# A change to a kernel

A Trainium2 kernel in Tile for eight cores. Each change is traced through the code before it is run; then its result is given, and at the end why.

## The inputs

From the reference program:

~~~python
D_MODEL = 1024
BATCH = 1
SEQ = 512
DEPTH = 1
N_HEADS_A = D_MODEL // 128
HEAD_DIM_A = 64
A_QK_WIDTH = N_HEADS_A * 2 * HEAD_DIM_A
A_V_WIDTH = N_HEADS_A * 2 * HEAD_DIM_A
N_HEADS_B = D_MODEL // 128
DK_B = 128
DV_B = 128
B_QK_WIDTH = N_HEADS_B * DK_B
B_V_WIDTH = N_HEADS_B * DV_B
CONV_B = 4
CHUNK_B = 64
N_BRANCH = 2
D_FF = ((8 * D_MODEL // 3 + 127) // 128) * 128
CONV_FF = 3
D_PLE = 256
N_BUCKETS = 32
MAX_DISTANCE = 128
Q_BLOCK = 128
EPS = 1e-6
NEG_INF = -1e30
SPLITS = (A_QK_WIDTH, A_QK_WIDTH, A_V_WIDTH, B_QK_WIDTH, B_QK_WIDTH, B_V_WIDTH, B_V_WIDTH, N_HEADS_B, N_HEADS_B, N_BRANCH * D_MODEL)
D_IN = sum(SPLITS)
kernel_name = "hybrid_diffattn_gdn_convffn_block"
~~~

The reference program's inputs, by name, type and shape, before any split over the cores:

~~~text
x: bfloat16 [1, 512, 1024]
p: bfloat16 [1, 1, 512, 256]
w_in: bfloat16 [1, 1024, 9232]
attn_norm: bfloat16 [1, 1024]
qnorm_a: bfloat16 [1, 64]
knorm_a: bfloat16 [1, 64]
lam_a: bfloat16 [1, 4, 64]
subln_a: bfloat16 [1, 128]
rel_bias: bfloat16 [32, 8]
conv_b: bfloat16 [1, 4, 3072]
a_log_b: bfloat16 [1, 8]
dt_bias_b: bfloat16 [1, 8]
onorm_b: bfloat16 [1, 128]
w_br_a: bfloat16 [1, 1024, 1024]
w_br_b: bfloat16 [1, 1024, 1024]
w_out: bfloat16 [1, 1024, 1024]
ffn_norm: bfloat16 [1, 1024]
w_up: bfloat16 [1, 1024, 5632]
conv_ff: bfloat16 [1, 3, 5632]
conv_ff_bias: bfloat16 [1, 5632]
w_down: bfloat16 [1, 2816, 1024]
ple_norm: bfloat16 [1, 1024]
w_ple_gate: bfloat16 [1, 1024, 1024]
w_ple_proj: bfloat16 [1, 256, 1024]
~~~

## The kernel

This version passes the check below. Parts that the changes do not touch are left out, as marked.

~~~python
import contextlib
import numpy as np
import concourse.bass as bass
from concourse import mybir
F32 = mybir.dt.float32
F16 = mybir.dt.float16
BF = mybir.dt.bfloat16
AF = mybir.ActivationFunctionType
ALU = mybir.AluOpType
AX = mybir.AxisListType
GROUPS = [list(range(8))]
EPS = 1e-6
LAM_INIT = 0.2
FT = [(0, 128), (128, 128), (256, 96)]
LNEXP = "natural_log_exp_and_others"
def input_shard_spec():
    ax = ("core_a", "core_b", "hbm")
    return {"p": (None, None, ax, None), "w_down": (None, ax, None)}
def _rel_onehot():
    n = np.arange(-127, 513)
    nf = np.maximum(n, 1).astype(np.float32)
    large = 16 + (np.log(nf / np.float32(16)) / np.float32(np.log(8.0)) * np.float32(16)).astype(np.int32)
    b = np.where(n < 16, n, np.minimum(large, 31))
    oh = np.zeros((33, 640), np.float32)
    for c, (nn, bb) in enumerate(zip(n, b)):
        if nn < 0:
            oh[32, c] = -1e30
        else:
            oh[bb, c] = 1.0
    return oh[:, ::-1].copy()
def kernel(tc, ins, outs):
    nc = tc.nc
    V, S, G, SP = nc.vector, nc.scalar, nc.gpsimd, nc.sync
    w_in = ins["w_in"][0]
    pid = nc.partition_id()
# ... lines 36 to 47 left out
    oh_d = nc.inline_tensor(_rel_onehot(), name="oh_d")
    class Chain:
        on = False
        prev = None
        def _run(self, fn, a, k):
            m = fn(*a, **k)
            if self.on and self.prev is not None:
                after(m, self.prev)
            self.prev = m
            return m
        def matmul(self, *a, **k):
            return self._run(nc.tensor.matmul, a, k)
        def transpose(self, *a, **k):
            return self._run(nc.tensor.transpose, a, k)
    T = Chain()
    def after(later, earlier, sync=False):
        cls = mybir.DependencyClass.Sync if sync else mybir.DependencyClass.NoSync
        tc.add_manual_dep(later.ins, earlier.ins.name, mybir.DependencyInfo(cls, mybir.DependencyReason.DATA), reason="order")
    with contextlib.ExitStack() as es:
        const = es.enter_context(tc.sbuf_pool(name="const", bufs=1))
        wts = es.enter_context(tc.sbuf_pool(name="wts", bufs=1))
        mid = es.enter_context(tc.sbuf_pool(name="mid", bufs=1))
# ... lines 70 to 74 left out
        def PS(tag, name, dt=F32, cols=512):
            return ps.tile([128, cols], dt, tag=tag, bufs={"mm": 3, "tp": 1, "g": 4}[tag], name=name)
        def W(shape, dt, name, tag=None, bufs=None, pool=None):
            kw = {}
            if tag:
                kw["tag"] = tag
            if bufs:
                kw["bufs"] = bufs
            return (pool or cur[0]).tile(shape, dt, name=name, **kw)
        oh = const.tile([33, 640], BF, name="oh")
        G.dma_start(out=oh[:], in_=oh_d[:, :])
        rb = const.tile([33, 1], BF, name="rb")
        V.memset(rb[:], 1.0)
        xs = early.tile([128, 4, 1024], BF, name="xs", tag="xs", bufs=1)
        xsrc = ins["x"][0].rearrange("(i p) c -> p i c", p=128)
        ca = const.tile([128, 128], F16, name="ca")
        rows = const.tile([32, 128], BF, name="rows")
        V.memset(rows[:], 0.0)
        SP.dma_start(out=xs[:, 0, :], in_=xsrc[:, 0, :])
        S.dma_start(out=xs[:, 1, :], in_=xsrc[:, 1, :])
        SP.dma_start(out=xs[:, 2, :], in_=xsrc[:, 2, :])
        S.dma_start(out=xs[:, 3, :], in_=xsrc[:, 3, :])
        SP.dma_start(out=ca[:], in_=ca_d[:, :])
        S.dma_start(out=rows[0:8, :], in_=ins["attn_norm"][0].rearrange("(k c) -> k c", c=128))
        G.dma_start(out=rb[0:32, :], in_=ins["rel_bias"][:, bass.ds(pid, 1)], allow_slow_non_contiguous=True)
        rowsc = const.tile([32, 128], BF, name="rowsc")
        V.memset(rowsc[:], 0.0)
        cbr = ins["conv_b"][0].rearrange("j (s c) -> j s c", s=3)
        for s_ in (1, 0, 2):
            G.dma_start(out=rowsc[4 * s_:4 + 4 * s_, :], in_=cbr[:, s_, bass.ds(pid * 128, 128)])
        w_in_r = w_in.rearrange("(k p) c -> p k c", p=128)
        wblk = {}
        def load_wblk(nm, base):
            t = wsm.tile([128, 8, 128], BF, name="w_" + nm, tag="w_" + nm, bufs=1)
            SP.dma_start(out=t[:], in_=w_in_r[:, :, bass.ds(pid * 128 + base, 128)])
            wblk[nm] = t
        wba = early.tile([128, 8, 2], BF, name="wba")
        for j in range(2):
            SP.dma_start(out=wba[:, :, j:j + 1], in_=w_in_r[:, :, bass.ds(pid + (7168 + 8 * j), 1)], allow_slow_non_contiguous=True)
        load_wblk("k", 4096)
        ad = const.tile([128, 2], BF, name="ad")
        cb = const.tile([128, 3 * 128 + 8 * 64], F16, name="cb")
        SP.dma_start(out=cb[:], in_=cb_d[:, :])
        load_wblk("q", 3072)
        rows2 = const.tile([32, 128], BF, name="rows2")
        V.memset(rows2[:], 0.0)
        for r_, nm in ((0, "qnorm_a"), (1, "knorm_a")):
            for j in range(2):
                SP.dma_start(out=rows2[r_:r_ + 1, j * 64:(j + 1) * 64], in_=ins[nm][0:1, :])
        load_wblk("qa", 0)
        SP.dma_start(out=rows2[2:3, :], in_=ins["subln_a"][0:1, :])
        SP.dma_start(out=rows2[3:4, :], in_=ins["onorm_b"][0:1, :])
        load_wblk("ka", 1024)
        SP.dma_start(out=rows2[8:16, :], in_=ins["ffn_norm"][0].rearrange("(k c) -> k c", c=128))
        SP.dma_start(out=rows2[16:24, :], in_=ins["ple_norm"][0].rearrange("(k c) -> k c", c=128))
        load_wblk("v", 5120)
        lamb = const.tile([128, 4, 64], BF, name="lamb")
        SP.dma_start(out=lamb[:].rearrange("p a b -> p (a b)"), in_=ins["lam_a"].rearrange("o a b -> o (a b)").to_broadcast([128, 256]))
        cfr = const.tile([4, 2, 352], BF, name="cfr")
        cfsrc = ins["conv_ff"][0].rearrange("j (g c) -> j g c", g=2)
# ... lines 135 to 138 left out
        x_my = wts.tile([128, 512], BF, name="x_my")
        wgl = []
        def load_wgl(hh, **kw):
            t = early.tile([128, 2, 2048], BF, name="wgl%d" % hh, **kw)
            SP.dma_start(out=t[:], in_=w_in_r[:, 2 * hh:2 * hh + 2, 7184:9232])
            wgl.append(t)
        for hh in range(3):
            load_wgl(hh)
        def load_full(nm, kt=8, later=None, **kw):
            t = wts.tile([128, kt, 1024], BF, name="wf_" + nm, **(dict(kw, bufs=1) if kw else {}))
            src = ins[nm][0].rearrange("(k p) c -> p k c", p=128)
            for hh in range(kt // 2):
                d_ = SP.dma_start(out=t[:, 2 * hh:2 * hh + 2, :], in_=src[:, 2 * hh:2 * hh + 2, :])
                if later is not None:
                    after(d_, later, sync=True)
            return t
        wz = const.tile([128, 512], BF, name="wz")
        V.memset(wz[:], 0.0)
        def warm(n, first=None):
            pz_ = PS("tp", "warm")
            for q_ in range(n):
                m_ = T.matmul(pz_[:], lhsT=wz[:, 0:128], rhs=wz[:], start=True, stop=True)
                if q_ == 0 and first is not None:
                    after(m_, first)
            return m_
        w_last = warm(18)
        id16 = ca[:]
        um16, flip16, pair16 = (cb[:, k * 128:(k + 1) * 128] for k in range(3))
        st64, idc = cb[:, 384:448], cb[:, 448:512]
        lv64 = [cb[:, 512 + k * 64:576 + k * 64] for k in range(6)]
        epst = const.tile([128, 1], F32, name="epst")
        V.memset(epst[:], EPS)
        idb = const.tile([128, 128], BF, name="idb")
        V.tensor_copy(idb[:], id16)
        tpv = PS("tp", "tpv", BF, 32)
        T.transpose(tpv[:], rows[:], idb[0:32, 0:32])
        cols = const.tile([128, 8], F32, name="cols")
        g_attn = lambda k: cols[:, k:k + 1]
# ... lines 177 to 182 left out
        for i in range(4):
            if i % 2 == 0:
                S.activation(junk[:], xs[:, i, :], AF.Square, accum_out=ssx[:, i:i + 1])
            else:
                V.scalar_tensor_tensor(junkv[:], xs[:, i, :], 1.0, xs[:, i, :], ALU.mult, ALU.mult, accum_out=ssx[:, i:i + 1])
        S.activation(rsx[:], ssx[:], AF.Ln, bias=epst[:], scale=1.0 / 1024)
        rsx_done = S.activation(rsx[:], rsx[:], AF.Exp, scale=-0.5)
        for i in range(4):
            dg_last = V.tensor_scalar(dg[:, i, :], id16, rsx[:, i:i + 1], None, ALU.mult)
        after(V.tensor_copy(cols[:], tpv[:, 0:8]), dg_last)
        hT = wsm.tile([128, 8, 512], F16, name="hT", tag="hT", bufs=1)
        for k in range(8):
            pt = PS("g" if k < 4 else "mm" if k < 7 else "tp", "pt")
            for i in range(4):
                pt_m = T.matmul(pt[:, i * 128:(i + 1) * 128], lhsT=xs[:, i, k * 128:(k + 1) * 128], rhs=dg[:, i, :], start=True, stop=True)
            if k % 2:
                hT_act = S.activation(hT[:, k, :], pt[:], AF.Copy, scale=g_attn(k))
            else:
                hT_last = V.tensor_scalar(hT[:, k, :], pt[:], g_attn(k), None, ALU.mult)
        G.dma_start(out=ad[:, 0:1], in_=ins["a_log_b"][0:1, bass.ds(pid, 1)].to_broadcast([128, 1]))
        G.dma_start(out=ad[:, 1:2], in_=ins["dt_bias_b"][0:1, bass.ds(pid, 1)].to_broadcast([128, 1]))
        flipb = const.tile([128, 128], BF, name="flipb")
        G.tensor_copy(flipb[:], flip16)
        id32 = const.tile([128, 128], F32, name="id32")
        G.tensor_copy(id32[:], id16)
        mneg = const.tile([128, 128], F16, name="mneg")
        G.tensor_scalar(mneg[:], um16, -1.0, 30000.0, ALU.add, ALU.mult)
        um32 = const.tile([128, 128], F32, name="um32")
        G.tensor_copy(um32[:], um16)
        pair32 = const.tile([128, 128], F32, name="pair32")
        G.tensor_copy(pair32[:], pair16)
        ones32 = const.tile([128, 128], F32, name="ones32")
        G.memset(ones32[:], 1.0)
        ones_b = const.tile([128, 128], BF, name="ones_b")
        G.memset(ones_b[:], 1.0)
        half_b = const.tile([128, 128], BF, name="half_b")
        G.memset(half_b[:], 0.0)
        for j in range(2):
            G.memset(half_b[j * 64:(j + 1) * 64, j * 64:(j + 1) * 64], 1.0)
        tpc = PS("tp", "tpc", BF, 32)
        T.transpose(tpc[:], rowsc[:], idb[0:32, 0:32])
        colc = const.tile([128, 12], F32, name="colc")
        after(V.tensor_copy(colc[:], tpc[:, 0:12]), hT_last)
        dgc = W([128, 12, 128], F16, "dgc")
        for m in (4, 5, 6, 7):
            dgck = V.tensor_scalar(dgc[:, m, :], id16, colc[:, m:m + 1], None, ALU.mult)
        for m in (0, 1, 2, 3, 8, 9, 10, 11):
            dgc_last = G.tensor_scalar(dgc[:, m, :], id16, colc[:, m:m + 1], 1.0, ALU.mult, ALU.mult)
        load_wgl(3, tag="xs", bufs=1)
        wpp = load_full("w_ple_proj", 2)
        p_my = wts.tile([64, 256], BF, name="p_my")
        SP.dma_start(out=p_my[:], in_=ins["p"][0, 0])
        wbra = load_full("w_br_a", tag="wpg")
        wbrb = load_full("w_br_b")
        for h in range(2):
            SP.dma_start(out=x_my[h * 64:(h + 1) * 64, :], in_=ins["x"][0, bass.ds(pid * 64, 64), h * 512:(h + 1) * 512])
        wout = load_full("w_out")
        def proj(nm, later=None):
            pp = PS("mm", "pp_" + nm)
            for k in range(8):
                m_ = T.matmul(pp[:], lhsT=wblk[nm][:, k, :], rhs=hT[:, k, :], start=(k == 0), stop=(k == 7))
                if later is not None and k == 0:
                    after(m_, later)
            return pp
        def gproj(nm, every=2):
            pp = PS("mm", "pp_" + nm)
            for k in range(8):
                T.matmul(pp[:], lhsT=wblk[nm][:, k, :], rhs=hT[:, k, :], start=(k == 0), stop=(k == 7))
                if k % every == every - 1:
                    yield
            return pp
        def conv(nm, s_, tag, later=None):
            pp = proj(nm, later)
            xp = W([128, 516], F16, "xp", tag="xp", bufs=2)
            V.memset(xp[:, 0:4], 0.0)
            V.tensor_copy(xp[:, 4:516], pp[:])
            pc = PS(tag, "pc_" + nm)
            for j in range(4):
                T.matmul(pc[:], lhsT=dgc[:, s_ * 4 + j, :], rhs=xp[:, 1 + j:513 + j], start=(j == 0), stop=(j == 3))
            return pc
        def sigmoid(src, nm, tag="sge", bufs=2, pool=None, later=None):
            e = W([128, 512], F32, nm, tag=tag, bufs=bufs, pool=pool)
            e0 = S.activation(e[:], src, AF.Exp, scale=-1.0)
            if later is not None:
                after(e0, later)
            S.activation(e[:], e[:], AF.Ln, bias=1.0)
            S.activation(e[:], e[:], AF.Exp, scale=-1.0)
            return e
        T.on = True
        def f_q1():
            nonlocal xpq
            ppq = yield from gproj("q", 1)
            xpq = W([128, 516], F16, "xp", tag="xp", bufs=2)
            G.memset(xpq[:, 0:4], 0.0)
            after(S.copy(xpq[:, 4:516], ppq[:]), rk_last)
        xpq = rk_last = None
        it_q = f_q1()
        pba = PS("g", "pba")
        ppk = PS("mm", "pp_k")
        for k in range(8):
            T.matmul(ppk[:], lhsT=wblk["k"][:, k, :], rhs=hT[:, k, :], start=(k == 0), stop=(k == 7))
            for i in range(4):
                T.matmul(pba[:, i * 2:i * 2 + 2], lhsT=hT[:, k, i * 128:(i + 1) * 128], rhs=wba[:, k, :], start=(k == 0 and i == 0), stop=(k == 7), skip_group_check=True)
        kn = W([128, 512], F16, "kn")
        xpk = W([128, 516], F16, "xp", tag="xp", bufs=2)
        G.memset(xpk[:, 0:4], 0.0)
        next(it_q)
        pbv = pba[:, 0:8].rearrange("p (i j) -> p j i", j=2)
        adf = W([128, 2], F32, "adf")
        after(V.tensor_copy(adf[:], ad[:]), hT_last)
        nea = W([128, 1], F32, "nea")
        after(S.activation(nea[:], adf[:, 0:1], AF.Exp), hT_act)
        beta = W([128, 4], F32, "beta")
        beta_e = S.activation(beta[:], pbv[:, 0, :], AF.Exp, scale=-1.0)
        ya = W([128, 4], F32, "ya")
        yb = W([128, 4], F32, "yb")
        pcks = []
        for h in range(2):
            xpk_last = V.tensor_copy(xpk[:, 4 + h * 256:260 + h * 256], ppk[:, h * 256:(h + 1) * 256])
            if h == 0:
                after(xpk_last, dgck)
                ya_ = V.tensor_scalar(ya[:], pbv[:, 1, :], adf[:, 1:2], None, ALU.add)
                after(ya_, xpk_last)
            else:
                after(xpk_last, ya_)
            pck = PS("g", "pck")
            for j in range(4):
                pck_last = T.matmul(pck[:, 0:256], lhsT=dgc[:, 4 + j, :], rhs=xpk[:, 1 + j + h * 256:257 + j + h * 256], start=(j == 0), stop=(j == 3))
            pcks.append(pck)
            next(it_q)
        ops = [beta_e]
        def act(*a, **k):
            m_ = S.activation(*a, **k)
            after(m_, ops[-1])
            ops.append(m_)
        act(yb[:], ya[:], AF.Abs)
        act(yb[:], yb[:], AF.Exp, scale=-1.0)
        act(yb[:], yb[:], AF.Ln, bias=1.0)
        V.tensor_scalar(beta[:], beta[:], 1.0, None, ALU.add)
        V.reciprocal(beta[:], beta[:])
        beta16 = W([128, 4], F16, "beta16")
        V.tensor_copy(beta16[:], beta[:])
        brow = PS("g", "brow")
        for hb in range(2):
            for c in range(4):
                T.matmul(brow[hb * 64:hb * 64 + 64, c * 64:c * 64 + 64], lhsT=beta16[:, c:c + 1].to_broadcast([128, 64]), rhs=id16[:, hb * 64:hb * 64 + 64], start=True, stop=True)
        for c in range(4):
            T.matmul(brow[0:64, 256 + c * 64:320 + c * 64], lhsT=beta16[:, c:c + 1].to_broadcast([128, 64]), rhs=id16[:, 64:128], start=True, stop=True)
        growm = PS("mm", "growm")
        for i in range(4):
            T.matmul(growm[:, i * 128:(i + 1) * 128], lhsT=id16, rhs=mneg[:], start=(i == 0), stop=False, skip_group_check=True)
        V.scalar_tensor_tensor(ya[:], ya[:], 0.0, yb[:], ALU.max, ALU.add)
        gg = W([128, 4], F32, "gg")
        V.tensor_scalar(gg[:], ya[:], nea[:], -1.0, ALU.mult, ALU.mult)
        T.matmul(pba[:, 16:20], lhsT=um32[:], rhs=gg[:], start=True, stop=True, skip_group_check=True)
        T.matmul(pba[:, 20:24], lhsT=ones32[:], rhs=gg[:], start=True, stop=True, skip_group_check=True)
        gcol = W([128, 8], F32, "gcol")
        ngcol = W([128, 4], F32, "ngcol")
        V.tensor_scalar(ngcol[:], pba[:, 16:20], -1.0, None, ALU.mult)
        for i in range(4):
            T.matmul(growm[:, i * 128:(i + 1) * 128], lhsT=gg[:, i:i + 1].to_broadcast([128, 128]), rhs=um32[:], start=False, stop=True, skip_group_check=True)
        V.tensor_copy(gcol[:], pba[:, 16:24])
        bm = W([128, 4, 64], F32, "bm")
        V.tensor_mul(bm[:], brow[:, 0:256].rearrange("p (a b) -> p a b", a=4), st64.unsqueeze(1).to_broadcast([128, 4, 64]))
        E16 = W([128, 4, 128], F16, "E16", tag="t3", bufs=1)
        sgks, aks, sqks, rks = [[W([128, 256], dt, nm, tag=nm, bufs=2) for _ in range(2)] for dt, nm in ((F32, "sgk"), (F32, "ak"), (BF, "sqk"), (F32, "rk"))]
        for h in range(2):
            act(sgks[h][:], pcks[h][:, 0:256], AF.Exp, scale=-1.0)
            act(sgks[h][:], sgks[h][:], AF.Ln, bias=1.0)
            act(sgks[h][:], sgks[h][:], AF.Exp, scale=-1.0)
            V.tensor_mul(aks[h][:], pcks[h][:, 0:256], sgks[h][:])
        for h in range(2):
            act(sqks[h][:], aks[h][:], AF.Square)
            if h == 0:
                for i in range(4):
                    act(E16[:, i, :], growm[:, i * 128:(i + 1) * 128], AF.Exp, bias=ngcol[:, i:i + 1])
        next(it_q)
        next(it_q)
        pnk = PS("tp", "pnk")
        for h in range(2):
            T.matmul(pnk[:, h * 256:(h + 1) * 256], lhsT=ones_b[:], rhs=sqks[h][:], start=True, stop=True)
            act(rks[h][:], pnk[:, h * 256:(h + 1) * 256], AF.Ln, bias=epst[:])
            act(rks[h][:], rks[h][:], AF.Exp, scale=-0.5)
            if h == 0:
                next(it_q)
        rk_last = ops[-1]
        while next(it_q, 0) is None:
            pass
        Ebc = W([128, 4, 64], F32, "Ebc")
        Eb0 = W([128, 4, 64], F32, "Eb0")
        V.tensor_mul(kn[:, 0:256], aks[0][:], rks[0][:])
        for hb in range(2):
            ph = slice(hb * 64, hb * 64 + 64)
            V.tensor_mul(Ebc[ph], E16[ph, :, ph], bm[ph])
        V.tensor_mul(Eb0[:], Ebc[:], lv64[0].unsqueeze(1).to_broadcast([128, 4, 64]))
        kn_last = V.tensor_mul(kn[:, 256:512], aks[1][:], rks[1][:])
        ng = 2
        HB = [slice(0, 64), slice(64, 128)]
        Bt = [[None] * 6 for _ in range(ng)]
        Tm, U = [None] * ng, [None] * ng
        idr = idc.unsqueeze(1).to_broadcast([128, 2, 64])
        fl = lambda t: t[:].rearrange("p a b -> p (a b)")
        Lts, Bx, KKs = [], [], []
        Uf = W([128, 4, 128], F16, "Uf")
        G.memset(Uf[:], 0.0)
        for g in range(ng):
            KK = PS("g", "KK")
            for c2 in range(2):
# ... lines 391 to 394 left out
                T.matmul(KK[0:64, 128 + c2 * 64:192 + c2 * 64], lhsT=kn[:, c * 128:c * 128 + 64], rhs=kn[:, c * 128 + 64:c * 128 + 128], start=True, stop=True)
            KKs.append(KK)
        for g in range(ng):
            Bt[g][0] = W([128, 2, 64], F16, "Bt0_%d" % g)
            V.tensor_mul(Bt[g][0][:], KKs[g][:, 0:128].rearrange("p (a b) -> p a b", a=2), Eb0[:, 2 * g:2 * g + 2, :])
        for g in range(ng):
            Lt = W([128, 2, 64], F16, "Lt%d" % g)
            V.tensor_mul(Lt[:], KKs[g][:, 0:128].rearrange("p (a b) -> p a b", a=2), Ebc[:, 2 * g:2 * g + 2, :])
            Lts.append(Lt)
        kx = W([64, ng, 128], F32, "kx")
        for g in range(ng):
            S.copy(kx[:, g, :], KKs[g][0:64, 128:256])
        def mk_bt(l):
            for g in range(ng):
                Bt[g][l] = W([128, 2, 64], F16, "Bt%d_%d" % (l, g))
                G.tensor_mul(Bt[g][l][:], Lts[g][:], lv64[l].unsqueeze(1).to_broadcast([128, 2, 64]))
        def blocks():
            for c2 in range(2):
                for hb in range(2):
                    yield c2, HB[hb], slice(c2 * 64, c2 * 64 + 64)
        for g in range(ng):
            pT = PS("g", "pT0")
            for c2, ph, sl in blocks():
                T.matmul(pT[ph, sl], lhsT=Bt[g][0][ph, c2, :], rhs=id16[ph, ph], start=True, stop=True)
            U[g] = W([128, 2, 64], F16, "U", tag="U%d" % g, bufs=2)
            V.tensor_sub(U[g][:], idr, Bt[g][0][:])
            Tm[g] = W([128, 2, 64], F16, "Tm", tag="Tm%d" % g, bufs=2)
            V.tensor_sub(Tm[g][:], idr, pT[:, 0:128].rearrange("p (a b) -> p a b", a=2))
        for l in range(1, 6):
            mk_bt(l)
        Ebx = W([64, 4, 64], F32, "Ebx")
        V.tensor_mul(Ebx[:], brow[0:64, 256:512].rearrange("p (a b) -> p a b", a=4), E16[0:64, :, 64:128])
        for g in range(ng):
            bx = W([64, 2, 64], F16, "Bx%d" % g)
            G.tensor_mul(bx[:], kx[:, g, :].rearrange("p (a b) -> p a b", a=2), Ebx[:, 2 * g:2 * g + 2, :])
            Bx.append(bx)
        raws = {}
        def f_raw(nm):
            pp = yield from gproj(nm)
            r_ = W([128, 512], F32, "raw_" + nm)
            (V.tensor_copy if nm == "qa" else S.copy)(r_[:], pp[:])
            sq = W([128, 512], BF, "sq_" + nm)
            G.tensor_mul(sq[:], r_[:], r_[:])
            raws[nm] = (r_, sq)
        def level(l, n1, n2):
# ... lines 440 to 448 left out
            for g in range(ng):
# ... lines 450 to 459 left out
                un = W([128, 2, 64], F16, "U", tag="U%d" % g, bufs=2)
                S.copy(fl(un), pTU[:, 128:256])
                U[g] = un
            fill(n2)
        def level_x():
            pZs, zns = [], []
            for g in range(ng):
# ... lines 467 to 470 left out
                zn = W([128, 2, 64], F16, "zn", tag="Pn%d" % g, bufs=2)
                V.tensor_scalar(zn[64:128].rearrange("p a b -> p (a b)"), pZ[64:128, 0:128], -1.0, None, ALU.mult)
                zns.append(zn)
            fill(1)
# ... lines 475 to 480 left out
                V.tensor_copy(Uf[0:64, 2 * g:2 * g + 2, 64:128], pZ[0:64, 256:384].rearrange("p (a b) -> p a b", a=2))
        def exchange(pairs, **kw):
            with tc.collective(replica_groups=GROUPS, shared_outs=[d for d, _ in pairs], sems=len(pairs)) as cc:
                for (dst, src), r in zip(pairs, cc.sems):
                    inc = cc.remote_dma_broadcast_einops(dst, src, remote_sem=r, **kw)
                    cc.wait_inc(r, inc, acquire=[dst])
        Bfull = W([128, 512], BF, "Bfull")
        def f_rel():
            rvs = W([1, 640], BF, "rvs")
            for a0, a1 in ((0, 512), (512, 640)):
                prv = PS("tp", "prv")
                T.matmul(prv[0:1, 0:a1 - a0], lhsT=rb[:], rhs=oh[:, a0:a1], start=True, stop=True)
                after(S.copy(rvs[:, a0:a1], prv[0:1, 0:a1 - a0]), rk_last)
            rv = rvs[0:1, 1:513]
            G.dma_start(out=Bfull[:], in_=bass.AP(tensor=rv.tensor, offset=rv.offset, ap=[list(rv.ap[0]), [1, 128], [1, 512]]))
        def f_small():
            nonlocal cols2, gq, neglam
            tpv2 = PS("tp", "tpv2", BF, 32)
            T.transpose(tpv2[:], rows2[:], idb[0:32, 0:32])
            cols2 = const.tile([128, 32], F32, name="cols2")
            V.tensor_copy(cols2[:], tpv2[:])
            V.tensor_scalar(cols2[:, 24:32], cols2[:, 16:24], 1.0 / 64, None, ALU.mult)
            gq = const.tile([128, 4], F32, name="gq")
            V.tensor_scalar(gq[:, 0:1], cols2[:, 0:1], 0.125, None, ALU.mult)
            V.tensor_copy(gq[:, 1:2], cols2[:, 1:2])
            V.tensor_scalar(gq[:, 2:3], cols2[:, 2:3], 1.0 - LAM_INIT, None, ALU.mult)
            nl = W([128, 2], F32, "nl")
            lp = W([128, 2, 64], F32, "lp")
            lv4 = lamb[:].rearrange("p (a b) c -> p a b c", b=2)
            after(V.tensor_mul(lp[:], lv4[:, :, 0, :], lv4[:, :, 1, :]), kn_last)
            V.tensor_reduce(nl[:], lp[:], AX.X, ALU.add)
            S.activation(nl[:], nl[:], AF.Exp)
            neglam = W([128, 1], F32, "neglam")
            V.tensor_sub(neglam[:], nl[:, 1:2], nl[:, 0:1])
            V.tensor_scalar(neglam[:], neglam[:], -LAM_INIT, None, ALU.add)
        cols2 = gq = neglam = None
        def f_q():
            nonlocal qs, sqq
            pcq = PS("mm", "pc_q")
            for j in range(4):
                T.matmul(pcq[:], lhsT=dgc[:, j, :], rhs=xpq[:, 1 + j:513 + j], start=(j == 0), stop=(j == 3))
                if j == 1:
                    yield
            sgq = sigmoid(pcq[:], "sgq", later=rk_last)
            qs = W([128, 512], F16, "qs")
            V.tensor_mul(qs[:], pcq[:], sgq[:])
            sqq = W([128, 512], BF, "sqq")
            S.activation(sqq[:], qs[:], AF.Square, scale=0.128)
        def f_v():
            nonlocal act_v
            pp = yield from gproj("v")
            xp = W([128, 516], F16, "xp", tag="xp", bufs=2)
            G.memset(xp[:, 0:4], 0.0)
            S.copy(xp[:, 4:516], pp[:])
            pcv = PS("mm", "pc_v")
            for j in range(4):
                T.matmul(pcv[:], lhsT=dgc[:, 8 + j, :], rhs=xp[:, 1 + j:513 + j], start=(j == 0), stop=(j == 3))
                if j % 2:
                    yield
            sgv = sigmoid(pcv[:], "sgv")
            act_v = W([128, 512], F16, "act_v")
            V.tensor_mul(act_v[:], pcv[:], sgv[:])
        def f_z():
            nonlocal siluz
            pz = yield from gproj("z")
            sz = sigmoid(pz[:], "sz")
            siluz = W([128, 512], F16, "siluz")
            V.scalar_tensor_tensor(siluz[:], pz[:], cols2[:, 3:4], sz[:], ALU.mult, ALU.mult)
        def f_cols():
            nonlocal egr, beg, kdc, el, qg
            grow = PS("mm", "grow")
            for i in range(4):
                T.matmul(grow[:, i * 128:(i + 1) * 128], lhsT=gg[:, i:i + 1].to_broadcast([128, 128]), rhs=um32[:], start=True, stop=True)
            egr = W([128, 512], F16, "egr")
            S.activation(egr[:], grow[:], AF.Exp)
            egc = W([128, 4], F32, "egc")
            after(S.activation(egc[:], gcol[:, 0:4], AF.Exp), rk_last)
            beg = W([128, 4], F32, "beg")
            V.tensor_mul(beg[:], beta[:], egc[:])
            kdc = W([128, 4], F32, "kdc")
            V.tensor_sub(kdc[:], gcol[:, 4:8], gcol[:, 0:4])
            after(S.activation(kdc[:], kdc[:], AF.Exp), rk_last)
            qg = W([128, 512], F16, "qg")
            G.tensor_mul(qg[:], qs[:], egr[:])
            el = W([128, 4], F32, "el")
            after(S.activation(el[:], gcol[:, 4:8], AF.Exp), rk_last)
        def f_aT():
            nonlocal aT
            QK = PS("mm", "QK")
            for i in range(4):
                sl = slice(i * 128, (i + 1) * 128)
                T.matmul(QK[:, sl], lhsT=kn[:, sl], rhs=qs[:, sl], start=True, stop=True)
            aT = W([128, 512], F16, "aT", tag="t2", bufs=1)
            V.tensor_mul(aT[:], QK[:], E16[:].rearrange("p a b -> p (a b)"))
        def f_tk():
            nonlocal kbeg, kdec
            tk = PS("tp", "tk", F16)
            for i in range(4):
                sl = slice(i * 128, (i + 1) * 128)
                T.transpose(tk[:, sl], kn[:, sl], id16)
            kbeg = W([128, 4, 128], F16, "kbeg")
            kdec = W([128, 4, 128], F16, "kdec")
            V.tensor_mul(kbeg[:], tk[:].rearrange("p (a b) -> p a b", a=4), beg[:].unsqueeze(2).to_broadcast([128, 4, 128]))
            for i in range(4):
                S.activation(kdec[:, i, :], tk[:, i * 128:(i + 1) * 128], AF.Copy, scale=kdc[:, i:i + 1])
        def f_tv():
            nonlocal vb_
            tv = PS("tp", "tv", F16)
            for i in range(4):
                sl = slice(i * 128, (i + 1) * 128)
                T.transpose(tv[:, sl], act_v[:, sl], id16)
            vb_ = W([128, 4, 128], F16, "vb_", tag="t3", bufs=1)
            V.tensor_mul(vb_[:], tv[:].rearrange("p (a b) -> p a b", a=4), beta[:].unsqueeze(2).to_broadcast([128, 4, 128]))
        qs = sqq = qg = act_v = siluz = egr = beg = kdc = el = aT = kbeg = kdec = vb_ = None
        qk = {}
        def f_qk(nm, gi):
            raw, sq = raws[nm]
            pn = PS("mm", "pn_" + nm)
            T.matmul(pn[:], lhsT=half_b[:], rhs=sq[:], start=True, stop=True)
            rn = W([128, 512], F32, "rn_" + nm, tag="rn", bufs=2)
            S.activation(rn[:], pn[:], AF.Ln, bias=epst[:], scale=1.0 / 64)
            S.activation(rn[:], rn[:], AF.Exp, scale=-0.5)
            t = W([128, 512], F16, nm + "n")
            V.scalar_tensor_tensor(t[:], raw[:], gq[:, gi:gi + 1], rn[:], ALU.mult, ALU.mult)
            qk[nm] = t
        va = W([128, 4, 128], F16, "va")
        def f_va():
            pva = PS("mm", "pva")
            for i in range(4):
                for k in range(8):
                    T.matmul(pva[:, i * 128:(i + 1) * 128], lhsT=hT[:, k, i * 128:(i + 1) * 128], rhs=wblk["va"][:, k, :], start=(k == 0), stop=(k == 7))
                yield
            S.copy(va[:].rearrange("p a b -> p (a b)"), pva[:])
# ... lines 614 to 655 left out
        def f_oa():
            nonlocal oaR
            to = PS("tp", "to", F16)
            for qi in range(4):
                T.transpose(to[:, qi * 128:(qi + 1) * 128], oan[:, qi, :], id16)
            oaT = W([128, 512], F16, "oaT", pool=mid)
            V.tensor_scalar(oaT[:], to[:], gq[:, 2:3], None, ALU.mult)
            oaR = W([128, 8, 64], F16, "oaR", pool=mid)
            exchange([(oaR[:], oaT[:].rearrange("p (s f) -> p s f", s=8))], rearrange="R p S f -> S p R f")
# ... lines 665 to 667 left out
        def f_gate(br):
            pgt = PS("mm", "pgt")
            for k in range(8):
                for h in range(2):
                    T.matmul(pgt[h * 64:(h + 1) * 64, :], lhsT=hmy[:, k, :], rhs=wgl[k // 2][:, k % 2, br * 1024 + h * 512:br * 1024 + (h + 1) * 512], start=(k == 0), stop=(k == 7))
                yield
            gates[br] = sigmoid(pgt[:], "gt%d" % br, tag="gt%d" % br, bufs=1, pool=mid)
        ple = W([128, 512], F32, "ple", pool=mid)
        cff = const.tile([128, 24], F32, name="cff")
        def f_ple():
            tpp = PS("tp", "tpp", BF, 128)
            for d in range(2):
                T.transpose(tpp[:, d * 64:(d + 1) * 64], p_my[:, d * 128:(d + 1) * 128], idb[0:64, 0:64])
            pT_ = W([128, 2, 64], BF, "pT_")
            V.tensor_copy(pT_[:].rearrange("p a b -> p (a b)"), tpp[:])
            pple = PS("mm", "pple")
            for d in range(2):
                for h in range(2):
                    T.matmul(pple[h * 64:(h + 1) * 64, :], lhsT=pT_[:, d, :], rhs=wpp[:, d, h * 512:(h + 1) * 512], start=(d == 0), stop=(d == 1))
            S.copy(ple[:], pple[:])
            tcf = PS("tp", "tcf", BF, 64)
            for g_ in range(2):
                for m, (f0, fn) in enumerate(FT):
                    c0 = (g_ * 3 + m) * 4
                    T.transpose(tcf[0:fn, c0:c0 + 4], cfr[:, g_, f0:f0 + fn], idb[0:4, 0:4])
            G.memset(cff[:], 0.0)
            for m, (f0, fn) in enumerate(FT):
# ... lines 695 to 697 left out
        def call(fn, *a):
            r = fn(*a)
            if r is not None:
                yield from r
        done = set()
        def fills():
            for item in ((f_v,), (f_q,), (f_cols,), (f_raw, "qa"), (f_tk,), (f_rel,), (f_small,), (f_aT,), (f_tv,), (f_raw, "ka"), (f_z,),
                         (f_qk, "qa", 0), (f_qk, "ka", 1), (f_va,), (f_A, 0), (f_A, 1), (f_B, 0), (f_A, 2), (f_B, 1), (f_A, 3), (f_B, 2),
                         (f_gate, 1), (f_B, 3), (f_gate, 0), (f_oa,), (f_ple,)):
                yield from call(*item)
                done.add(item[0])
                yield
        it = fills()
        def fill(n):
            for _ in range(n):
                next(it, None)
        def fill_to(fn):
            while fn not in done:
                next(it)
        for l in range(1, 6):
            level(l, 1, 2)
        level_x()
        fill_to(f_tv)
        after(G.tensor_copy(hmy[:], hT[:, :, bass.ds(pid * 64, 64)]), dgc_last)
        wupr = ins["w_up"][0].rearrange("(k p) (g c) -> p k g c", p=128, g=2)
        wups = []
        for k, nm in enumerate(("k", "q", "qa", "ka", "va", "v", "z")):
            t = wsm.tile([128, 2, 352], BF, name="wup%d" % k, tag="w_" + nm, bufs=1)
            SP.dma_start(out=t[:], in_=wupr[:, k, :, bass.ds(pid * 352, 352)])
            wups.append(t[:])
        wmix = wsm.tile([128, 3 * 1024 + 704], BF, name="wmix", tag="hT", bufs=1)
        wups.append(wmix[:, 3072:3776].rearrange("p (g c) -> p g c", g=2))
        SP.dma_start(out=wups[7], in_=wupr[:, 7, :, bass.ds(pid * 352, 352)])
        wdn = wmix[:, 0:3072].rearrange("p (m c) -> p m c", m=3)
        SP.dma_start(out=wdn[:, 0:2, :], in_=ins["w_down"][0, 0:256, :].rearrange("(k p) c -> p k c", p=128))
# ... lines 733 to 745 left out
        mhalf = const.tile([128, 1], F32, name="mhalf")
        V.memset(mhalf[:], -0.5)
        lnb = const.tile([128, 1], F32, name="lnb")
        V.memset(lnb[:], 128.0 * EPS * EPS)
        rno = []
        def o_norm(h):
            sl = slice(h * 256, (h + 1) * 256)
            sq = W([128, 256], BF, "sq_o", tag="sqk", bufs=2)
            S.activation(sq[:], oT[:, sl], AF.Square)
            pn = PS("tp", "pn_o")
            T.matmul(pn[:, 0:256], lhsT=ones_b[:], rhs=sqq[:, sl], start=True, stop=False)
            T.matmul(pn[:, 0:256], lhsT=ones_b[:], rhs=sq[:], start=False, stop=True)
            rn = W([128, 256], F32, "rn_o", tag="sgk", bufs=2)
            S.activation(rn[:], pn[:, 0:256], AF.Ln, bias=lnb[:], scale=1.0 / 128)
            S.activation(rn[:], rn[:], AF.Exp, scale=-0.5)
            rno.append(rn)
# ... lines 762 to 797 left out
        T.on = False
# ... lines 799 to 801 left out
        def tok_mm(lhs, w, name, f=None):
            pm = PS("mm", name)
            n = 512 if f is None else 256
            c0 = 0 if f is None else f * 256
            for k in range(8):
                for h in range(2):
                    T.matmul(pm[h * 64:(h + 1) * 64, 0:n], lhsT=lhs(k), rhs=w[:, k, h * 512 + c0:h * 512 + c0 + n], start=(k == 0), stop=(k == 7))
            return pm
        junk2 = W([128, 512], F16, "junk2")
        HS = [slice(0, 256), slice(256, 512)]
        KO = [(0, 4, 1, 5), (2, 6, 3, 7)]
# ... lines 813 to 828 left out
        def half_mm(lhs, w, name, later=None):
            pms = [PS("mm", name) for _ in range(2)]
            for kh in range(2):
                for f in range(2):
                    for n_, k in enumerate(KO[kh]):
                        for h in range(2):
                            m_ = T.matmul(pms[f][h * 64:(h + 1) * 64, 0:256], lhsT=lhs(kh, k), rhs=w[:, k, h * 512 + f * 256:h * 512 + (f + 1) * 256], start=(kh == 0 and n_ == 0), stop=(kh == 1 and n_ == 3))
                            if later is not None and kh == 0:
                                after(m_, later[f])
            return pms
# ... lines 839 to 846 left out
        def rstd(s_, nm):
            pr = PS("g", "pr_" + nm, F32, 1)
            for f in range(2):
                T.matmul(pr[:], lhsT=pair32[:], rhs=s_[:, f:f + 1], start=(f == 0), stop=(f == 1))
            r = W([128, 1], F32, "rr_" + nm)
            l0 = S.activation(r[:], pr[:], AF.Ln, bias=epst[:], scale=1.0 / 1024)
            l1 = S.activation(r[:], r[:], AF.Exp, scale=-0.5)
            return r, l0, l1
        r1, _, le1 = rstd(s1, "x1")
# ... lines 856 to 874 left out
        def up_mm(m, g_, c):
            f0, fn = FT[m]
            for h in range(2):
                prev = last_up[0]
                last_up[0] = T.matmul(pu[m, g_][0:fn, :].rearrange("p (r t) -> p r t", t=64), lhsT=wups[h * 4 + c][:, g_, f0:f0 + fn], rhs=h2[c][:, :, h, :], start=(c == 0 and h == 0), stop=(c == 3 and h == 1))
                if prev is not None:
                    after(last_up[0], prev)
# ... lines 882 to 892 left out
        for th in range(2):
            for c in range(4):
                for h in range(2):
                    m_ = T.matmul(pu[2, 1][0:fn, th * 256:(th + 1) * 256].rearrange("p (r t) -> p r t", t=64), lhsT=wups[h * 4 + c][:, 1, f0:f0 + fn], rhs=h2[c][:, 4 * th:4 * th + 4, h, :], start=(c == 0 and h == 0 and th == 0), stop=(c == 3 and h == 1), skip_group_check=True)
                    after(m_, last_up[0])
                    last_up[0] = m_
        def acc_taps(m, g_, acc, a0, a1):
            fn = FT[m][1]
            u = pu[m, g_]
            c0 = (g_ * 3 + m) * 4
            S.activation(acc[0:fn, a0:a1], u[0:fn, a0:a1], AF.Identity, bias=cff[0:fn, c0 + 3:c0 + 4], scale=cff[0:fn, c0 + 2:c0 + 3])
            for d in (1, 2):
                b0 = max(a0, d)
                V.scalar_tensor_tensor(acc[0:fn, b0:a1], u[0:fn, b0 - d:a1 - d], cff[0:fn, c0 + 2 - d:c0 + 3 - d], acc[0:fn, b0:a1], ALU.mult, ALU.add)
# ... lines 907 to 1001 left out
~~~

## The check

Each version is built for the chip and then run in the instruction-level simulator with its race detector on. The run must end, and the outputs must be finite and agree with the reference within bounds. A version can fail by a data race, a semaphore race, a deadlock, NaN or inf, wrong values, a read of memory that it has not written, or a refusal by the build. The simulator fills memory that was never written with NaN and refuses most reads of bytes that still belong to an earlier tile. Tile gives a tile its slot at its first write; tiles of one tag take their slots in the order in which the code first writes them, while other ready work may be reordered; a deadlock over slots is found when the kernel is built.

## Change 1, to the kernel above

~~~diff
--- before.py
+++ after.py
@@ -82,7 +82,6 @@
                 kw["bufs"] = bufs
             return (pool or cur[0]).tile(shape, dt, name=name, **kw)
         oh = const.tile([33, 640], BF, name="oh")
-        G.dma_start(out=oh[:], in_=oh_d[:, :])
         rb = const.tile([33, 1], BF, name="rb")
         V.memset(rb[:], 1.0)
         xs = early.tile([128, 4, 1024], BF, name="xs", tag="xs", bufs=1)
@@ -96,12 +95,13 @@
         S.dma_start(out=xs[:, 3, :], in_=xsrc[:, 3, :])
         SP.dma_start(out=ca[:], in_=ca_d[:, :])
         S.dma_start(out=rows[0:8, :], in_=ins["attn_norm"][0].rearrange("(k c) -> k c", c=128))
-        G.dma_start(out=rb[0:32, :], in_=ins["rel_bias"][:, bass.ds(pid, 1)], allow_slow_non_contiguous=True)
         rowsc = const.tile([32, 128], BF, name="rowsc")
         V.memset(rowsc[:], 0.0)
         cbr = ins["conv_b"][0].rearrange("j (s c) -> j s c", s=3)
         for s_ in (1, 0, 2):
             G.dma_start(out=rowsc[4 * s_:4 + 4 * s_, :], in_=cbr[:, s_, bass.ds(pid * 128, 128)])
+        G.dma_start(out=oh[:], in_=oh_d[:, :])
+        G.dma_start(out=rb[0:32, :], in_=ins["rel_bias"][:, bass.ds(pid, 1)], allow_slow_non_contiguous=True)
         w_in_r = w_in.rearrange("(k p) c -> p k c", p=128)
         wblk = {}
         def load_wblk(nm, base):
@@ -190,9 +190,20 @@
         for i in range(4):
             dg_last = V.tensor_scalar(dg[:, i, :], id16, rsx[:, i:i + 1], None, ALU.mult)
         after(V.tensor_copy(cols[:], tpv[:, 0:8]), dg_last)
+        tpc = PS("tp", "tpc", BF, 32)
+        T.transpose(tpc[:], rowsc[:], idb[0:32, 0:32])
+        colc = const.tile([128, 12], F32, name="colc")
+        after(V.tensor_copy(colc[:], tpc[:, 0:12]), dg_last)
+        dgc = W([128, 12, 128], F16, "dgc")
+        dgc_last = None
+        for m in (4, 5, 6, 7, 0, 1, 2, 3, 8, 9, 10, 11):
+            d_ = G.tensor_scalar(dgc[:, m, :], id16, colc[:, m:m + 1], 1.0, ALU.mult, ALU.mult)
+            if dgc_last is not None:
+                after(d_, dgc_last)
+            dgc_last = d_
         hT = wsm.tile([128, 8, 512], F16, name="hT", tag="hT", bufs=1)
         for k in range(8):
-            pt = PS("g" if k < 4 else "mm" if k < 7 else "tp", "pt")
+            pt = PS("g" if 3 <= k < 7 else "mm", "pt")
             for i in range(4):
                 pt_m = T.matmul(pt[:, i * 128:(i + 1) * 128], lhsT=xs[:, i, k * 128:(k + 1) * 128], rhs=dg[:, i, :], start=True, stop=True)
             if k % 2:
@@ -219,15 +230,17 @@
         G.memset(half_b[:], 0.0)
         for j in range(2):
             G.memset(half_b[j * 64:(j + 1) * 64, j * 64:(j + 1) * 64], 1.0)
-        tpc = PS("tp", "tpc", BF, 32)
-        T.transpose(tpc[:], rowsc[:], idb[0:32, 0:32])
-        colc = const.tile([128, 12], F32, name="colc")
-        after(V.tensor_copy(colc[:], tpc[:, 0:12]), hT_last)
-        dgc = W([128, 12, 128], F16, "dgc")
-        for m in (4, 5, 6, 7):
-            dgck = V.tensor_scalar(dgc[:, m, :], id16, colc[:, m:m + 1], None, ALU.mult)
-        for m in (0, 1, 2, 3, 8, 9, 10, 11):
-            dgc_last = G.tensor_scalar(dgc[:, m, :], id16, colc[:, m:m + 1], 1.0, ALU.mult, ALU.mult)
+        T.on = True
+        prv = PS("tp", "prv")
+        T.matmul(prv[0:1, :], lhsT=rb[:], rhs=oh[:, 1:513], start=True, stop=True)
+        prv2 = PS("g", "prv2", F32, 128)
+        T.matmul(prv2[0:1, 0:127], lhsT=rb[:], rhs=oh[:, 513:640], start=True, stop=True)
+        rvs = W([1, 639], BF, "rvs")
+        after(V.tensor_copy(rvs[:, 0:512], prv[0:1, :]), hT_last)
+        after(V.tensor_copy(rvs[:, 512:639], prv2[0:1, 0:127]), hT_last)
+        Bfull = W([128, 512], BF, "Bfull")
+        rv = rvs[0:1, :]
+        after(G.dma_start(out=Bfull[:], in_=bass.AP(tensor=rv.tensor, offset=rv.offset, ap=[list(rv.ap[0]), [1, 128], [1, 512]])), dgc_last)
         load_wgl(3, tag="xs", bufs=1)
         wpp = load_full("w_ple_proj", 2)
         p_my = wts.tile([64, 256], BF, name="p_my")
@@ -274,8 +287,15 @@
             ppq = yield from gproj("q", 1)
             xpq = W([128, 516], F16, "xp", tag="xp", bufs=2)
             G.memset(xpq[:, 0:4], 0.0)
-            after(S.copy(xpq[:, 4:516], ppq[:]), rk_last)
-        xpq = rk_last = None
+            pps["q"] = ppq
+        def f_v1():
+            nonlocal xpv
+            ppv = yield from gproj("v")
+            xpv = W([128, 516], F16, "xp", tag="xp", bufs=2)
+            G.memset(xpv[:, 0:4], 0.0)
+            pps["v"] = ppv
+        xpq = xpv = rk_last = None
+        pps = {}
         it_q = f_q1()
         pba = PS("g", "pba")
         ppk = PS("mm", "pp_k")
@@ -300,7 +320,6 @@
         for h in range(2):
             xpk_last = V.tensor_copy(xpk[:, 4 + h * 256:260 + h * 256], ppk[:, h * 256:(h + 1) * 256])
             if h == 0:
-                after(xpk_last, dgck)
                 ya_ = V.tensor_scalar(ya[:], pbv[:, 1, :], adf[:, 1:2], None, ALU.add)
                 after(ya_, xpk_last)
             else:
@@ -309,7 +328,8 @@
             for j in range(4):
                 pck_last = T.matmul(pck[:, 0:256], lhsT=dgc[:, 4 + j, :], rhs=xpk[:, 1 + j + h * 256:257 + j + h * 256], start=(j == 0), stop=(j == 3))
             pcks.append(pck)
-            next(it_q)
+            if h == 0:
+                next(it_q)
         ops = [beta_e]
         def act(*a, **k):
             m_ = S.activation(*a, **k)
@@ -322,18 +342,24 @@
         V.reciprocal(beta[:], beta[:])
         beta16 = W([128, 4], F16, "beta16")
         V.tensor_copy(beta16[:], beta[:])
+        tpv2 = PS("tp", "tpv2", BF, 32)
+        T.transpose(tpv2[:], rows2[:], idb[0:32, 0:32])
+        cols2 = const.tile([128, 32], F32, name="cols2")
+        V.tensor_copy(cols2[:], tpv2[:])
+        gq = const.tile([128, 4], F32, name="gq")
+        growm = PS("mm", "growm")
+        for i in range(4):
+            T.matmul(growm[:, i * 128:(i + 1) * 128], lhsT=id16, rhs=mneg[:], start=(i == 0), stop=False, skip_group_check=True)
         brow = PS("g", "brow")
         for hb in range(2):
             for c in range(4):
                 T.matmul(brow[hb * 64:hb * 64 + 64, c * 64:c * 64 + 64], lhsT=beta16[:, c:c + 1].to_broadcast([128, 64]), rhs=id16[:, hb * 64:hb * 64 + 64], start=True, stop=True)
         for c in range(4):
             T.matmul(brow[0:64, 256 + c * 64:320 + c * 64], lhsT=beta16[:, c:c + 1].to_broadcast([128, 64]), rhs=id16[:, 64:128], start=True, stop=True)
-        growm = PS("mm", "growm")
-        for i in range(4):
-            T.matmul(growm[:, i * 128:(i + 1) * 128], lhsT=id16, rhs=mneg[:], start=(i == 0), stop=False, skip_group_check=True)
         V.scalar_tensor_tensor(ya[:], ya[:], 0.0, yb[:], ALU.max, ALU.add)
         gg = W([128, 4], F32, "gg")
         V.tensor_scalar(gg[:], ya[:], nea[:], -1.0, ALU.mult, ALU.mult)
+        next(it_q)
         T.matmul(pba[:, 16:20], lhsT=um32[:], rhs=gg[:], start=True, stop=True, skip_group_check=True)
         T.matmul(pba[:, 20:24], lhsT=ones32[:], rhs=gg[:], start=True, stop=True, skip_group_check=True)
         gcol = W([128, 8], F32, "gcol")
@@ -351,22 +377,22 @@
             act(sgks[h][:], sgks[h][:], AF.Ln, bias=1.0)
             act(sgks[h][:], sgks[h][:], AF.Exp, scale=-1.0)
             V.tensor_mul(aks[h][:], pcks[h][:, 0:256], sgks[h][:])
-        for h in range(2):
-            act(sqks[h][:], aks[h][:], AF.Square)
-            if h == 0:
-                for i in range(4):
-                    act(E16[:, i, :], growm[:, i * 128:(i + 1) * 128], AF.Exp, bias=ngcol[:, i:i + 1])
-        next(it_q)
-        next(it_q)
+        act(sqks[0][:], aks[0][:], AF.Square)
+        V.tensor_mul(sqks[1][:], aks[1][:], aks[1][:])
+        for i in range(4):
+            act(E16[:, i, :], growm[:, i * 128:(i + 1) * 128], AF.Exp, bias=ngcol[:, i:i + 1])
+        while next(it_q, 0) is None:
+            pass
+        it_v = f_v1()
+        next(it_v)
         pnk = PS("tp", "pnk")
         for h in range(2):
             T.matmul(pnk[:, h * 256:(h + 1) * 256], lhsT=ones_b[:], rhs=sqks[h][:], start=True, stop=True)
             act(rks[h][:], pnk[:, h * 256:(h + 1) * 256], AF.Ln, bias=epst[:])
             act(rks[h][:], rks[h][:], AF.Exp, scale=-0.5)
-            if h == 0:
-                next(it_q)
+            next(it_v)
         rk_last = ops[-1]
-        while next(it_q, 0) is None:
+        for _ in it_v:
             pass
         Ebc = W([128, 4, 64], F32, "Ebc")
         Eb0 = W([128, 4, 64], F32, "Eb0")
@@ -401,13 +427,20 @@
             Lt = W([128, 2, 64], F16, "Lt%d" % g)
             V.tensor_mul(Lt[:], KKs[g][:, 0:128].rearrange("p (a b) -> p a b", a=2), Ebc[:, 2 * g:2 * g + 2, :])
             Lts.append(Lt)
+        act(xpq[:, 4:516], pps["q"][:], AF.Copy)
         kx = W([64, ng, 128], F32, "kx")
         for g in range(ng):
-            S.copy(kx[:, g, :], KKs[g][0:64, 128:256])
+            act(kx[:, g, :], KKs[g][0:64, 128:256], AF.Copy)
+        act(xpv[:, 4:516], pps["v"][:], AF.Copy)
         def mk_bt(l):
             for g in range(ng):
                 Bt[g][l] = W([128, 2, 64], F16, "Bt%d_%d" % (l, g))
-                G.tensor_mul(Bt[g][l][:], Lts[g][:], lv64[l].unsqueeze(1).to_broadcast([128, 2, 64]))
+                m_ = (V if l == 1 else G).tensor_mul(Bt[g][l][:], Lts[g][:], lv64[l].unsqueeze(1).to_broadcast([128, 2, 64]))
+                if bt_prev[0] is not None and l > 1:
+                    after(m_, bt_prev[0])
+                if l > 1:
+                    bt_prev[0] = m_
+        bt_prev = [None]
         def blocks():
             for c2 in range(2):
                 for hb in range(2):
@@ -484,36 +517,22 @@
                 for (dst, src), r in zip(pairs, cc.sems):
                     inc = cc.remote_dma_broadcast_einops(dst, src, remote_sem=r, **kw)
                     cc.wait_inc(r, inc, acquire=[dst])
-        Bfull = W([128, 512], BF, "Bfull")
-        def f_rel():
-            rvs = W([1, 640], BF, "rvs")
-            for a0, a1 in ((0, 512), (512, 640)):
-                prv = PS("tp", "prv")
-                T.matmul(prv[0:1, 0:a1 - a0], lhsT=rb[:], rhs=oh[:, a0:a1], start=True, stop=True)
-                after(S.copy(rvs[:, a0:a1], prv[0:1, 0:a1 - a0]), rk_last)
-            rv = rvs[0:1, 1:513]
-            G.dma_start(out=Bfull[:], in_=bass.AP(tensor=rv.tensor, offset=rv.offset, ap=[list(rv.ap[0]), [1, 128], [1, 512]]))
         def f_small():
-            nonlocal cols2, gq, neglam
-            tpv2 = PS("tp", "tpv2", BF, 32)
-            T.transpose(tpv2[:], rows2[:], idb[0:32, 0:32])
-            cols2 = const.tile([128, 32], F32, name="cols2")
-            V.tensor_copy(cols2[:], tpv2[:])
-            V.tensor_scalar(cols2[:, 24:32], cols2[:, 16:24], 1.0 / 64, None, ALU.mult)
-            gq = const.tile([128, 4], F32, name="gq")
-            V.tensor_scalar(gq[:, 0:1], cols2[:, 0:1], 0.125, None, ALU.mult)
-            V.tensor_copy(gq[:, 1:2], cols2[:, 1:2])
-            V.tensor_scalar(gq[:, 2:3], cols2[:, 2:3], 1.0 - LAM_INIT, None, ALU.mult)
+            nonlocal neglam
             nl = W([128, 2], F32, "nl")
             lp = W([128, 2, 64], F32, "lp")
             lv4 = lamb[:].rearrange("p (a b) c -> p a b c", b=2)
             after(V.tensor_mul(lp[:], lv4[:, :, 0, :], lv4[:, :, 1, :]), kn_last)
             V.tensor_reduce(nl[:], lp[:], AX.X, ALU.add)
             S.activation(nl[:], nl[:], AF.Exp)
+            G.tensor_scalar(cols2[:, 24:32], cols2[:, 16:24], 1.0 / 64, None, ALU.mult)
+            G.tensor_scalar(gq[:, 0:1], cols2[:, 0:1], 0.125, None, ALU.mult)
+            G.tensor_copy(gq[:, 1:2], cols2[:, 1:2])
+            G.tensor_scalar(gq[:, 2:3], cols2[:, 2:3], 1.0 - LAM_INIT, None, ALU.mult)
             neglam = W([128, 1], F32, "neglam")
             V.tensor_sub(neglam[:], nl[:, 1:2], nl[:, 0:1])
             V.tensor_scalar(neglam[:], neglam[:], -LAM_INIT, None, ALU.add)
-        cols2 = gq = neglam = None
+        neglam = None
         def f_q():
             nonlocal qs, sqq
             pcq = PS("mm", "pc_q")
@@ -528,13 +547,9 @@
             S.activation(sqq[:], qs[:], AF.Square, scale=0.128)
         def f_v():
             nonlocal act_v
-            pp = yield from gproj("v")
-            xp = W([128, 516], F16, "xp", tag="xp", bufs=2)
-            G.memset(xp[:, 0:4], 0.0)
-            S.copy(xp[:, 4:516], pp[:])
             pcv = PS("mm", "pc_v")
             for j in range(4):
-                T.matmul(pcv[:], lhsT=dgc[:, 8 + j, :], rhs=xp[:, 1 + j:513 + j], start=(j == 0), stop=(j == 3))
+                T.matmul(pcv[:], lhsT=dgc[:, 8 + j, :], rhs=xpv[:, 1 + j:513 + j], start=(j == 0), stop=(j == 3))
                 if j % 2:
                     yield
             sgv = sigmoid(pcv[:], "sgv")
@@ -701,7 +716,7 @@
                 yield from r
         done = set()
         def fills():
-            for item in ((f_v,), (f_q,), (f_cols,), (f_raw, "qa"), (f_tk,), (f_rel,), (f_small,), (f_aT,), (f_tv,), (f_raw, "ka"), (f_z,),
+            for item in ((f_v,), (f_q,), (f_cols,), (f_raw, "qa"), (f_tk,), (f_aT,), (f_tv,), (f_small,), (f_raw, "ka"), (f_z,),
                          (f_qk, "qa", 0), (f_qk, "ka", 1), (f_va,), (f_A, 0), (f_A, 1), (f_B, 0), (f_A, 2), (f_B, 1), (f_A, 3), (f_B, 2),
                          (f_gate, 1), (f_B, 3), (f_gate, 0), (f_oa,), (f_ple,)):
                 yield from call(*item)
~~~

### Trace

1. Hunks in order.
- `oh` and `rb` DMAs move behind the three `rowsc` DMAs on the Pool queue.
- `tpc`, `colc` and all 12 `dgc` blocks move ahead of `hT`; all `dgc` blocks go to G in a chain. `pt` tags become mm for k=0,1,2,7 and g for k=3..6.
- `T.on = True` comes earlier; `prv` (tp), `prv2` (g), `rvs` [1,639] and `Bfull` are built there.
- `f_q1` leaves its copy out; `f_v1` and `xpv` (tag xp, 2 slots) and `pps` are new. `dgck` goes; one `next(it_q)` becomes conditional.
- `tpv2`, `cols2`, `gq` move up; `growm` goes before `brow`; a `next(it_q)` is added after `gg`.
- `sqks[1]` goes to V; `it_q` is drained earlier; `it_v` is interleaved with `pnk`.
- `xpq`, `kx` and `xpv` copies join the `act` chain; `mk_bt(1)` goes to V.
- `f_rel` goes; `f_small` shrinks and uses G; `f_v` keeps the convolution and what follows it; `f_small` follows `f_tv`.

2. Input DMAs. `V.memset(rb[:], 1.0)` still precedes the DMA into `rb[0:32]`, so row 32 stays 1. `oh` is written whole and read only by the two `prv` matmuls. Both DMAs depend on nothing later on Pool. The float-to-bf16 cast of `oh` stays on G, where the Trainium skill's DMA page requires casts to be.

3. tp tag, one slot: `warm`, `tpv`, `tpc`, `prv`, `tpv2`, `pnk`. Each needs the previous reader. `tpv` is read by the `cols` copy (after `dg_last`), `tpc` by `colc`, `prv` by the first `rvs` copy (after `hT_last`), `tpv2` by `cols2`. Could `prv` stop PE while `hT_last` needs PE? `T.on` is true only after the `pt` loop, and the edge from `prv` points back to the previous T call; the `hT` copies need `pt` matmuls and `cols`, copied from `tpv`, and all of these precede it. No cycle here.

4. mm tag, three slots: `pt0`, `pt1`, `pt2`, then `pt7` when `hT[:,0]` is copied, then `ppk` and `ppq` as `pt1`, `pt2` empty, and `growm` as `pt7` empties. `ppv` is the next one, first written at `next(it_v)`. `ppk` is done by then: its readers are the two `xpk` copies, needed by the `pck` matmuls earlier in the chain. So `ppv` takes that slot while `ppq` still holds its own. `pcv` then takes `growm`'s slot, after the E16 activations, and `pcq` that of `ppq`, after the `xpq` copy. All these releases come from operations written earlier.

5. g tag, four slots: `pt3`..`pt6`, then `prv2`, `pba`, `pck0`, `pck1`, then `brow`, `KK0`, `KK1`, `pT0_0`, `pT0_1`. `brow` needs a slot freed, likely that of `prv2`, by the copy `rvs[:, 512:639]`, which waits on V for `hT_last` only. `KK0` follows the `gcol` copy. `pT0_1` may find `brow` still held, since `Ebx` is written later, and can take the slot of `KK0` once that is freed: by `Bt[0][0]`, `Lt` and `kx[:,0,:]`. That `kx` copy now stands behind `act(xpq[:, 4:516], ...)`. Does the `xpq` copy need `pT0`? It needs `ppq`, complete since the drain of `it_q`, and a slot already taken by its memset. Hence `KK0` is released and PE proceeds.

6. xp tag, two slots: `xpk`, `xpq`, `xpv`, first written in that order by three G memsets. `xpv` needs `xpk` free, whose last readers are the `pck` matmuls at h=1, ahead of `ppv` in the T chain. `xpq` holds the other until `f_q`. No fourth xp tile appears in the printed calls. `conv` is printed but no printed line calls it.

7. Generators. `gproj("q", 1)` yields 8 times. Trips: 1 after `ppk`, 2 in the loop at h=0, 3 after `gg`, then the `while` takes 4..8 and stops when the default 0 returns, with `pps["q"]` set. `gproj("v")` yields 4 times: 1 at `next(it_v)`, 2 and 3 in the `pnk` loop, 4 in `for _ in it_v`, after which `pps["v"]` and `xpv` are set. Both are read later. `pps` is bound before the first `next`.

8. `growm` order. i=0 has start=True and clears the bank; i=1..3 overwrite on clear bits; the `gg` matmuls add with start=False. `brow` and `ppq` matmuls now in between lie in other banks, and by the PSUM page of the Trainium skill a clear covers only the bank written. The sums survive.

9. Is the bias table shifted wrongly? Formerly element (p,j) read old index 1+p+j. Now `oh[:, 1:513]` fills rvs 0..511 and `oh[:, 513:640]` fills 512..638, so new index p+j holds the same column. The largest index is 127+511=638, the last of 639 elements. Each matmul keeps to one bank: 512 and 127 fp32.

10. G work. `dgc` reads `id16` and `colc`, both SBUF, in the operand form already used on G; the `after` edges go backward. The `Bfull` DMA waits for `rvs` on V, which needs `hT`, `oh` and `rb`, and no later G work. In `f_small`, G reads `cols2`, an SBUF copy of the PSUM tile, so no PSUM operand reaches G. The form `1.0 / 64, None, ALU.mult` is new on G in the printed lines; the Trainium skill does not say that a single operation is barred, and its operands are plain SBUF fp32. This leaves some doubt, without a failure.

11. Names and first reads. `cols2` and `gq` lose their None reset together with their `nonlocal`; only `neglam` keeps both. `gq` is filled in `f_small`, before `f_qk` in the list and before `f_oa`; `f_z` reads column 3, written by the copy from `tpv2`. `dgck` has no printed reader left. `bt_prev` is bound before the call loop. `xpv` columns 0:4 and 4:516 are both written before `f_v`. `sqks[1]` and the V form of `mk_bt(1)` take SBUF inputs starting at partition 0.

12. Does the shorter list disturb later slots? Through `f_tv` it holds about 14 yields: `f_v` 3, `f_q` 2, `f_cols` 1 if it has no hidden yield, `f_raw` 5, `f_tk`, `f_aT`, `f_tv` one each. The printed level calls may therefore run past `f_tv`, and `fill_to(f_tv)` may then be a no-op with `f_raw("ka")` part done. Its mm tile would be finished by later fills. `vb_` (t3) still follows `f_aT`, which reads E16. The `w_ka` DMA waits for release by all accessors, which is what Tile generates. Lines 733 to 745 and parts of `level`, `level_x`, `f_cols`, `f_A`, `f_B` are left out, so their tag use is not judged.

13. Weighing. No ordering edge points forward, slot reuse closes on each tag, and the values are unchanged. The riskiest new access is `xpv` in the slot of `xpk` with `ppv` in the bank of `ppk`; it is closed by the `pck` matmuls and `xpk` copies standing earlier in the chain. Residual doubt lies in the G single-operation form and the unseen fills. The forecast is a pass.

Verdict before the run: it passes the check (chance of passing: 77 in 100).

### Result

The version passed the check.

## Why change 1 passed

A near version read memory that it had not written, or went out of bounds:

~~~text
concourse.bass_interp.WorkerFailure: Worker process crashed during simulation: 1 (exit code 1), 2 (exit code 1), 3 (exit code 1), 4 (exit code 1), 5 (exit code 1), 6 (exit code 1), 7 (exit code 1), 8 (exit code 1)
Worker 1 raised ValueError: rvs_314: access pattern [[512, 1], [1, 128], [1, 512]] at element offset 0, with 2-byte elements, spans bytes [0, 1278) of each partition, counted from the tensor's first byte there, but the tensor's bytes there are [0, 1024). On trn2 a run past the end does not wrap into the next partition: it lands on whatever is allocated after the tensor in the same one. Keep the access inside the tensor, or allocate one tensor that covers the whole range
[cut]
~~~

From that version to this one:

~~~diff
--- before.py
+++ after.py
@@ -234,6 +234,9 @@
         prv = PS("tp", "prv")
         T.matmul(prv[0:1, :], lhsT=rb[:], rhs=oh[:, 1:513], start=True, stop=True)
-        rvs = W([1, 512], BF, "rvs")
-        after(V.tensor_copy(rvs[:], prv[0:1, :]), hT_last)
+        prv2 = PS("g", "prv2", F32, 128)
+        T.matmul(prv2[0:1, 0:127], lhsT=rb[:], rhs=oh[:, 513:640], start=True, stop=True)
+        rvs = W([1, 639], BF, "rvs")
+        after(V.tensor_copy(rvs[:, 0:512], prv[0:1, :]), hT_last)
+        after(V.tensor_copy(rvs[:, 512:639], prv2[0:1, 0:127]), hT_last)
         Bfull = W([128, 512], BF, "Bfull")
         rv = rvs[0:1, :]
~~~

The easiest place to break is the diagonal read that builds `Bfull`. Its access pattern `[1, 128], [1, 512]` starts at `rvs[0:1, :]`, so the last element is 127 + 511 = 638. That takes 639 two-byte elements, 1278 bytes. `rvs = W([1, 639], BF, "rvs")` holds exactly that many. The two copies write all of it: columns 0 to 511 from `prv` and 512 to 638 from `prv2`, so nothing unwritten is read.

The near version had `W([1, 512], BF, "rvs")`, 1024 bytes, under the same pattern. The message gives both spans: [0, 1278) against [0, 1024). The added `prv2` matmul supplies `oh[:, 513:640]`, which by `_rel_onehot` are distances -1 to -127, the masked ones.

The kernel before the change used `rvs` of 640 with `rv = rvs[0:1, 1:513]`: its last index was 1 + 638 = 639, also inside. Shifting the matmul slices by one keeps every value.

The deciding rule is in the message: the whole pattern must stay inside the tensor. The Trainium skill's DMA page agrees, stating that such a run does not wrap to the next partition but reads what is allocated after the tensor in the same one.

On a chip. No chip run of this version is shown, and a pass in the simulator leaves that open.

The trace in hindsight. The forecast was right. Step 9 decided it: it computed the largest index, 638, against 639 elements and showed that index p+j holds the former column. Nothing in step 9 is false. Step 12 errs in one detail: it names `f_cols` among the parts left out, while the listing prints that function whole, and it has no yield, so its count of 1 is certain. Recounts agree: 8 yields for `gproj("q", 1)`, 4 for `gproj("v")`, and 3 + 2 + 1 + 5 + 1 + 1 + 1 = 14 through `f_tv`.

Step 13 named `xpv` as the riskiest access, whereas the near run shows the `Bfull` source was the narrow one; step 9 had closed that. Step 12 rested on left-out lines and said so.

The pass settles step 10's doubt: the build accepts `G.tensor_scalar` with `None` as second scalar. It also shows that the unseen fills cause no failure in the check.

To carry over. When a staging row read through a hand-built overlapping pattern is resized or re-based, compute the sum of step times (count - 1) over the dims within the partition, plus the offset, and check that the tensor both contains that element and has every element that the pattern reads written.
